# A change to a kernel

A Trainium2 kernel in raw Bass for eight cores. Each change is traced through the code before it is run; then its result is given, and at the end why.

## The inputs

From the reference program:

~~~python
D_MODEL = 1024
BATCH = 8
SEQ = 4096
DEPTH = 2
N_META = 16
BLOCK = 128
N_PAD = BLOCK - N_META
NEG_INF = -1e30
FOX_HEADS = 8
FOX_HEAD_DIM = 64
FOX_WIDTH = FOX_HEADS * FOX_HEAD_DIM
MLA_HEADS = 8
MLA_NOPE_DIM = 64
MLA_ROPE_DIM = 32
MLA_V_DIM = 64
MLA_Q_RANK = 384
MLA_KV_RANK = 256
MLA_WIDTH = MLA_HEADS * MLA_V_DIM
ROPE_THETA = 10000.0
N_EXPERTS = 16
N_GROUPS = 4
EXPERTS_PER_GROUP = N_EXPERTS // N_GROUPS
TOP_K = 2
D_EXPERT = 256
LN_EPS = 1e-5
RMS_EPS = 1e-6
ALPHA = (2 * DEPTH) ** 0.25
BETA = (8 * DEPTH) ** -0.25
OFF_FOX_Q = FOX_WIDTH
OFF_FOX_K = OFF_FOX_Q + FOX_WIDTH
OFF_FOX_V = OFF_FOX_K + FOX_WIDTH
OFF_FOX_F = OFF_FOX_V + FOX_HEADS
OFF_MLA_CQ = OFF_FOX_F + MLA_Q_RANK
OFF_MLA_CKV = OFF_MLA_CQ + MLA_KV_RANK
OFF_MLA_KR = OFF_MLA_CKV + MLA_ROPE_DIM
OFF_G_FOX = OFF_MLA_KR + D_MODEL
IN_COLS = OFF_G_FOX + D_MODEL
SPLITS = (OFF_FOX_Q, OFF_FOX_K, OFF_FOX_V, OFF_FOX_F, OFF_MLA_CQ, OFF_MLA_CKV, OFF_MLA_KR, OFF_G_FOX)
def setup_inputs(seed: int = 0) -> dict:
    key = jax.random.key(seed)
    ks = jax.random.split(key, 24)
    f32 = jnp.float32
    nrm = lambda k, shape, scale: jax.random.normal(k, shape, f32) * scale
    gain = lambda k, shape: 1.0 + 0.02 * jax.random.normal(k, shape, f32)
    return {
        "x": jax.random.normal(ks[0], (BATCH, SEQ, D_MODEL), f32),
        "meta_tokens": nrm(ks[1], (N_META, D_MODEL), 1.0),
        "ln_in_g": gain(ks[2], (D_MODEL,)),
        "ln_in_b": nrm(ks[3], (D_MODEL,), 0.02),
        "w_in": nrm(ks[4], (DEPTH, D_MODEL, IN_COLS), D_MODEL ** -0.5),
        "fox_f_bias": 2.0 + nrm(ks[5], (DEPTH, FOX_HEADS), 0.1),
        "fox_w_o": nrm(ks[6], (DEPTH, FOX_WIDTH, D_MODEL), BETA * FOX_WIDTH ** -0.5),
        "mla_q_norm": gain(ks[7], (DEPTH, MLA_Q_RANK)),
        "mla_w_uq": nrm(ks[8], (DEPTH, MLA_Q_RANK, MLA_HEADS * (MLA_NOPE_DIM + MLA_ROPE_DIM)), MLA_Q_RANK ** -0.5),
        "mla_kv_norm": gain(ks[9], (DEPTH, MLA_KV_RANK)),
        "mla_w_ukv": nrm(ks[10], (DEPTH, MLA_KV_RANK, MLA_HEADS * (MLA_NOPE_DIM + MLA_V_DIM)), MLA_KV_RANK ** -0.5),
        "mla_w_o": nrm(ks[11], (DEPTH, MLA_WIDTH, D_MODEL), BETA * MLA_WIDTH ** -0.5),
        "w_out": nrm(ks[12], (DEPTH, D_MODEL, D_MODEL), BETA * D_MODEL ** -0.5),
        "ln1_g": gain(ks[13], (DEPTH, D_MODEL)),
        "ln1_b": nrm(ks[14], (DEPTH, D_MODEL), 0.02),
        "router_w": nrm(ks[15], (D_MODEL, N_EXPERTS), D_MODEL ** -0.5),
        "router_b": nrm(ks[16], (N_EXPERTS,), 0.01),
        "w_gate": nrm(ks[17], (DEPTH, N_EXPERTS, D_MODEL, D_EXPERT), D_MODEL ** -0.5),
        "w_up": nrm(ks[18], (DEPTH, N_EXPERTS, D_MODEL, D_EXPERT), D_MODEL ** -0.5),
        "w_down": nrm(ks[19], (DEPTH, N_EXPERTS, D_EXPERT, D_MODEL), BETA * D_EXPERT ** -0.5),
        "ln2_g": gain(ks[20], (DEPTH, D_MODEL)),
        "ln2_b": nrm(ks[21], (DEPTH, D_MODEL), 0.02),
    }
~~~

## The kernel

This version passes the check below. Parts that the changes do not touch are left out, as marked.

~~~python
import numpy as np
import concourse.bass as bass
import concourse.mybir as mybir
from concourse.bass_utils import run_bass_kernel_spmd
F32 = mybir.dt.float32
BF16 = mybir.dt.bfloat16
I32 = mybir.dt.int32
AF = mybir.ActivationFunctionType
ALU = mybir.AluOpType
AX = mybir.AxisListType
D = 1024
KC = 8
SEQ = 4096
NMETA = 16
NPAD = 112
T = SEQ + 128
NT = T // 128
# ... lines 18 to 21 left out
MT = (2 * T + NE * (MS - 1)) // MS
TP = 4352
XROWS = NE * TP
WROW = 2 * KC * DE + 2 * D
CR_EOFF, CR_KD, CR_THR, CR_IOTA, CR_LT = 0, 16, 32, 49, 49 + MT
CR_N = 49 + MT + 256
IN_COLS = 4264
ALPHA = (2 * DEPTH) ** 0.25
# ... lines 30 to 35 stand in the diff
class Op:
    __slots__ = ("eng", "meth", "args", "kw", "dma", "idx", "marked", "waits", "dsem", "dval", "ticket")
    def __init__(self, eng, meth, args, kw, dma):
        self.eng, self.meth, self.args, self.kw, self.dma = eng, meth, args, kw, dma
# ... lines 40 to 43 left out
class Rec:
    ENGS = ("pe", "act", "dve", "pool", "sp")
    NQ = 12
    def __init__(self):
        self.ops = {e: [] for e in self.ENGS}
        self.state = {}
        self.seen = {e: {p: -1 for p in self.ENGS} for e in self.ENGS}
# ... lines 51 to 54 left out
    def _st(self, key):
        buf, sub = key if isinstance(key, tuple) else (key, None)
        d = self.state.setdefault(buf, {})
        return buf, sub, d
    def _deps(self, reads, writes):
        deps = []
        for key in reads:
            buf, sub, d = self._st(key)
            subs = list(d.keys()) if sub is None else [s for s in (sub, None) if s in d]
# ... lines 64 to 69 stand in the diff
            for s in subs:
                if d[s][0] is not None:
                    deps.append(d[s][0])
                deps.extend(d[s][1])
        return deps
    def _update(self, op, reads, writes):
        for key in reads:
            buf, sub, d = self._st(key)
            if sub is None:
                for s in list(d.keys()):
                    d[s][1].append(op)
                d.setdefault(None, [None, []])
                if op not in d[None][1]:
                    d[None][1].append(op)
            else:
                d.setdefault(sub, [None, []])[1].append(op)
        for key in writes:
            buf, sub, d = self._st(key)
            if sub is None:
# ... lines 89 to 92 left out
    def op(self, eng, meth, *args, r=(), w=(), dma=False, final=False, **kw):
# ... lines 94 to 96 left out
        if self.pending.get(eng):
            o.waits.extend(self.pending[eng])
            self.pending[eng] = []
        for dpo in self._deps(r, w):
            if dpo is o:
                continue
            if dpo.dma:
# ... lines 104 to 107 left out
                o.waits.append(dpo)
            else:
# ... lines 110 to 115 left out
                o.waits.append(dpo)
        if dma:
# ... lines 118 to 122 left out
            if prev > 0 and self.seen_dma[eng].get(o.dsem, 0) < prev:
                self.seen_dma[eng][o.dsem] = prev
                o.waits.append(("dma", o.dsem, prev))
# ... lines 126 to 157 left out
    def replay(self, nc, sems, dsems):
# ... lines 159 to 165 left out
        with nc.Block() as block:
            for e in self.ENGS:
                ops = self.ops[e]
                last = (e == "sp")
# ... lines 170 to 191 left out
class K:
# ... lines 193 to 199 left out
    def dram_in(self, name, shape, dt=F32):
        h = self.nc.dram_tensor(name, list(shape), dt, kind="ExternalInput")
        self.inp[name] = h
        return h.ap()
    def dram_out(self, name, shape, dt=F32):
        return self.nc.dram_tensor(name, list(shape), dt, kind="ExternalOutput").ap()
    def dram(self, name, shape, dt):
        return self.nc.dram_tensor(name, list(shape), dt).ap()
    def sb(self, name, shape, dt):
        return self._at(name, shape, dt, "persist")
    def _at(self, name, shape, dt, region):
# ... lines 211 to 213 left out
        if region == "persist":
            off = self.sb_off
            self.sb_off += nbytes
            assert self.ph_off is None, "persistent alloc after phase alloc"
        else:
            if self.ph_off is None:
                self.ph_off = self.sb_off
            off = self.ph_off
# ... lines 222 to 225 left out
    def psb(self, name, shape, dt):
        return self._at(name, shape, dt, "phase")
# ... lines 228 to 232 left out
    def pe(self, meth, *a, **k):
        return self.R.op("pe", meth, *a, **k)
    def act(self, meth, *a, **k):
        return self.R.op("act", meth, *a, **k)
    def dve(self, meth, *a, **k):
        return self.R.op("dve", meth, *a, **k)
    def pool(self, meth, *a, **k):
        return self.R.op("pool", meth, *a, **k)
    def dma(self, out, in_, r=(), w=(), cast=False, final=False):
        eng = "pool" if cast else "sp"
        return self.R.op(eng, "dma_start", out=out, in_=in_, r=r, w=w, dma=True, final=final)
# ... lines 244 to 253 left out
def setup(k):
    nc = k.nc
    C = Ctx()
    k.C = C
    C.x = k.dram_in("x", [T, D])
    C.ln_in_g = k.dram_in("ln_in_g", [D]); C.ln_in_b = k.dram_in("ln_in_b", [D])
    C.w_in = k.dram_in("w_in", [DEPTH, D, IN_COLS])
    C.fox_f_bias = k.dram_in("fox_f_bias", [DEPTH, 8])
    C.fox_w_o = k.dram_in("fox_w_o", [DEPTH, 512, D])
    C.mla_q_norm = k.dram_in("mla_q_norm", [DEPTH, 384])
    C.mla_w_uq = k.dram_in("mla_w_uq", [DEPTH, 384, 768])
    C.mla_kv_norm = k.dram_in("mla_kv_norm", [DEPTH, 256])
    C.mla_w_ukv = k.dram_in("mla_w_ukv", [DEPTH, 256, 1024])
    C.mla_w_o = k.dram_in("mla_w_o", [DEPTH, 512, D])
    C.w_out = k.dram_in("w_out", [DEPTH, D, D])
    C.ln1_g = k.dram_in("ln1_g", [DEPTH, D]); C.ln1_b = k.dram_in("ln1_b", [DEPTH, D])
    C.router_w = k.dram_in("router_w", [D, NE]); C.router_b = k.dram_in("router_b", [NE])
    C.w_moe = k.dram_in("w_moe", [DEPTH, NE, 128, WROW])
# ... lines 272 to 279 stand in the diff
    C.c_pcol = k.dram_in("c_pcol", [128, 1])
    C.c_ones8 = k.dram_in("c_ones8", [8, T])
    C.c_cs = k.dram_in("c_cs", [128, T])
    C.out = k.dram_out("out", [SEQ, D])
    C.H = [k.dram("Hs%d" % i, [T, D], F32) for i in range(2)]
    C.WB = [k.dram("WB%d" % i, [NE * 128, WROW], BF16) for i in range(DEPTH)]
    C.XG = k.dram("XG", [XROWS, D], BF16)
# ... lines 287 to 294 stand in the diff
    C.identb = k.sb("identb", [128, 128], BF16)
    C.utb = k.sb("utb", [128, 128], BF16)
    C.onesb = k.sb("onesb", [128, 128], BF16)
    C.padcol = k.sb("padcol", [128, 1], F32)
    C.rowm = k.sb("rowm", [128, NT, NE], F32)
    C.gate = k.sb("gate", [128, NT, 2], F32)
    C.yidx = k.sb("yidx", [128, NT, 2], I32)
    C.xrow = k.sb("xrow", [128, NT, 2], I32)
    C.run = k.sb("run", [128, 5, NE], F32)
    C.nhalf = k.sb("nhalf", [128, 2], F32)
    k.pool("memset", C.nhalf[:], -0.5, w=["nhalf"])
    k.pool("memset", C.onesb[:], 1.0, w=["onesb"])
    k.dma(C.utb[:], C.c_ut, w=["utb"], cast=True)
    for row in (64, 65, 66):
        k.dma(C.QTf[:, row, :], C.c_ones8, w=[("QTf", "ones%d" % row)], cast=True)
    k.dma(C.KTf[:, 67, :], C.c_ones8, w=[("KTf", "ones")], cast=True)
    k.dma(C.identb[:], C.c_ident, w=["identb"], cast=True)
    k.dma(C.padcol[:], C.c_padcol, w=["padcol"])
    return C
NLN = 4
def alloc_ln(k, hb=True, n=NLN):
    C = k.C
    C.lnx = [k.psb("lnx%d" % i, [128, D], F32) for i in range(n)]
    C.hb = [k.psb("hb%d" % i, [128, D], BF16) for i in range(n)] if hb else None
    C.lst = [k.psb("lst%d" % i, [128, 12], F32) for i in range(n)]
    C.lmv = [k.psb("lmv%d" % i, [128, 8], F32) for i in range(n)]
    C.gbc = k.psb("gbc", [128, D], F32); C.bbc = k.psb("bbc", [128, D], F32)
    C.ln_pending = []
def load_ln_params(k, g1d, b1d, scale=None):
    C = k.C
# ... lines 325 to 329 left out
def ln_flush(k, keep=0):
    C = k.C
    while len(C.ln_pending) > keep:
        C.ln_pending.pop(0)()
def ln_gen(k, items, emit, scale=1.0):
    C = k.C
# ... lines 336 to 338 left out
    for part in (items[:half], items[half:]):
        for (s, i) in part:
            x, st, mv, X, ST, MV = names(s)
# ... lines 342 to 345 left out
    for (s, i) in items:
        x, st, mv, X, ST, MV = names(s)
# ... lines 348 to 350 left out
    for (s, i) in items:
        x, st, mv, X, ST, MV = names(s)
        k.dve("scalar_tensor_tensor", out=mv[:, 5:6], in0=mv[:, 0:1], scalar=-1.0, in1=mv[:, 4:5],
              op0=ALU.mult, op1=ALU.mult, r=[MV], w=[MV])
    for (s, i) in items:
        x, st, mv, X, ST, MV = names(s)
        k.act("activation", out=x[:], in_=x[:], func=AF.Identity, scale=mv[:, 4:5], bias=mv[:, 5:6], r=[X, MV], w=[X])
    yield
    for (s, i) in items:
        x, st, mv, X, ST, MV = names(s)
        k.dve("tensor_tensor", out=x[:], in0=x[:], in1=C.gbc[:], op=ALU.mult, r=[X, "gbc"], w=[X])
    yield
    for (s, i) in items:
        x, st, mv, X, ST, MV = names(s)
# ... lines 365 to 369 left out
def emit_hT(k, dst, dname):
    C = k.C
    def emit(s, i):
# ... lines 373 to 375 left out
        def deferred():
            bk = 6 + (i % 2)
            pst = C.bank[bk][:].bitcast(BF16)
            for kc in range(KC):
                k.pe("transpose", out=pst[:, kc * 128:(kc + 1) * 128], in_=hb[:, kc * 128:(kc + 1) * 128],
                     identity=C.identb[:], r=[HB, "identb"], w=[("bank", bk)])
# ... lines 382 to 385 left out
def emit_rows(k, dst, dname):
    C = k.C
    def emit(s, i):
        x, X = C.lnx[s], ("lnx", s)
        k.act("activation", out=C.hT[:, i, :, :].rearrange("p k t -> p (k t)"), in_=x[:], func=AF.Copy, scale=1.0 / ALPHA,
# ... lines 391 to 394 left out
    C = k.C
# ... lines 396 to 399 left out
    C = k.C
# ... lines 401 to 403 left out
def load_combine(k, Hin, hin_name, n):
    C = k.C
    yb = [[k.psb("yb%d_%d" % (a, b), [128, D], F32) for b in range(2)] for a in range(n)]
    cnt = [0]
    def load(s, i):
# ... lines 409 to 413 left out
        for j in range(2):
            k.dve("scalar_tensor_tensor", out=C.lnx[s][:], in0=yb[q][j][:], scalar=C.gate[:, i, j:j + 1], in1=C.lnx[s][:],
                  op0=ALU.mult, op1=ALU.add, r=[("yb", (q, j)), ("gate", i // 4), ("lnx", s)], w=[("lnx", s)])
# ... lines 417 to 426 stand in the diff
    k.new_phase()
    win = C.w_in[l].rearrange("(kc p) c -> p kc c", p=128)
    wv = k.psb("wv", [128, KC, 512], BF16)
    wcqf = k.psb("wcqf", [128, KC, 392], BF16)
# ... lines 431 to 437 stand in the diff
    junk = k.psb("junk", [128, 384], BF16)
    cqn = [k.psb("cqn%d" % i, [128, 640], BF16) for i in range(2)]
    gq = k.psb("gq", [128, 8], F32)
    z_all = k.psb("z_all", [128, NT, 8], F32)
# ... lines 442 to 445 left out
    augT = k.psb("augT", [32, T], BF16)
    stg = [k.psb("stg%d" % i, [128, 512], BF16) for i in range(3)]
    rt = [k.psb("rt%d" % i, [128, 512], F32) for i in range(2)]
    lf_all = k.psb("lf_all", [128, NT, 8], F32)
    carry = k.psb("carry", [128, NT, 8], F32)
    aug_all = k.psb("aug_all", [128, NT, 32], F32)
    hb_all = k.psb("hb_all", [128, NT, 8], BF16)
    cs = k.psb("cs", [128, T], F32)
# ... lines 454 to 460 left out
    k.dma(wv[:], win[:, :, OV:OV + 512], w=["wv"], cast=True)
    k.dma(wcqf[:], win[:, :, OF:OF + 392], w=["wcqf"], cast=True)
    k.dma(wckv[:], win[:, :, OCKV:OCKV + 256], w=["wckv"], cast=True)
    k.dma(wkr[:], win[:, :, OKR:OKR + 32], w=["wkr"], cast=True)
    k.dma(fbias[:], bcast_row(C.fox_f_bias[l], 8), w=["fbias"])
    for kc in range(3):
# ... lines 467 to 475 stand in the diff
        s_ = i % 2
        tc = slice(i * 128, (i + 1) * 128)
        b0 = 3 * s_
        for (bk, w_, wn, ncol) in ((b0, wv, "wv", 512), (b0 + 1, wcqf, "wcqf", 392), (b0 + 2, wckv, "wckv", 256)):
            for kc in range(KC):
                k.pe("matmul", C.bank[bk][:, 0:ncol], lhsT=C.hT[:, i, kc, :], rhs=w_[:, kc, :], start=(kc == 0), stop=(kc == KC - 1),
                     r=[("hT", i), wn], w=[("bank", bk)])
    def chain_tile(i):
        s_ = i % 2
        tc = slice(i * 128, (i + 1) * 128)
        b0 = 3 * s_
        bv, ba, bb = C.bank[b0], C.bank[b0 + 1], C.bank[b0 + 2]
# ... lines 488 to 494 stand in the diff
        cq = cqn[s_]; CQ = ("cqn", s_)
        k.dve("tensor_scalar", out=cq[:, 0:384], in0=ba[:, 8:392], scalar1=m[:, 6:7], scalar2=None, op0=ALU.mult, r=[M, ("bank", b0 + 1)], w=[CQ])
        k.dve("tensor_scalar", out=cq[:, 384:640], in0=bb[:, 0:256], scalar1=m[:, 7:8], scalar2=None, op0=ALU.mult, r=[M, ("bank", b0 + 2)], w=[CQ])
        pst = C.bank[6 + s_][:].bitcast(BF16)
        for j in range(5):
            k.pe("transpose", out=pst[:, j * 128:(j + 1) * 128], in_=cq[:, j * 128:(j + 1) * 128], identity=C.identb[:],
                 r=[CQ, "identb"], w=[("bank", 6 + s_)])
        k.act("activation", out=cqnT[:, :, tc], in_=pst[:, 0:384].rearrange("p (k t) -> p k t", k=3), func=AF.Copy,
              r=[("bank", 6 + s_)], w=[("cqnT", i)])
        k.act("activation", out=ckvnT[:, :, tc], in_=pst[:, 384:640].rearrange("p (k t) -> p k t", k=2), func=AF.Copy,
              r=[("bank", 6 + s_)], w=[("ckvnT", i)])
    pend_chain = []
    def stepA_push(i):
        mm_tile(i)
        if pend_chain:
            chain_tile(pend_chain.pop(0))
        pend_chain.append(i)
# ... lines 512 to 519 left out
    for i0 in range(0, NT, NLN):
        tiles = list(range(i0, min(NT, i0 + NLN)))
# ... lines 522 to 562 left out
        bk = 2 + (i0 // 4) % 2
# ... lines 564 to 579 left out
        s_ = c % 2
# ... lines 581 to 585 left out
        for gi, (g0, n) in enumerate(GROUPS):
# ... lines 587 to 598 left out
    for gi, (g0, n) in enumerate(GROUPS):
# ... lines 600 to 624 left out
    for h in range(8):
        for gi, (g0, n) in enumerate(GROUPS):
# ... lines 627 to 629 left out
            for kc in range(3):
                k.pe("matmul", C.bank[bA][0:96, 0:n], lhsT=wuq[:, kc, h * 96:(h + 1) * 96], rhs=cqnT[:, kc, g0:g0 + n], start=(kc == 0), stop=(kc == 2),
                     r=["wuq", "cqnT"], w=[("bank", bA)])
            for kc in range(3):
                k.pe("matmul", C.bank[bB][0:96, 0:n], lhsT=wuqR[:, kc, h * 96:(h + 1) * 96], rhs=cqnT[:, kc, g0:g0 + n], start=(kc == 0), stop=(kc == 2),
                     r=["wuqR", "cqnT"], w=[("bank", bB)])
            for kc in range(2):
                k.pe("matmul", C.bank[bC][0:64, 0:n], lhsT=wukv[:, kc, h * 64:(h + 1) * 64], rhs=ckvnT[:, kc, g0:g0 + n], start=(kc == 0), stop=(kc == 1),
                     r=["wukv", "ckvnT"], w=[("bank", bC)])
            k.act("activation", out=qs[0:64, 0:n], in_=C.bank[bA][0:64, 0:n], func=AF.Copy, r=[("bank", bA)], w=[QS])
            k.dve("tensor_tensor", out=rt[0][64:96, 0:n], in0=C.bank[bA][64:96, 0:n], in1=cs[64:96, g0:g0 + n], op=ALU.mult, r=[("bank", bA), "cs"], w=[("rt", 0)])
            k.dve("tensor_tensor", out=rt[1][64:96, 0:n], in0=C.bank[bB][64:96, 0:n], in1=cs[96:128, g0:g0 + n], op=ALU.mult, r=[("bank", bB), "cs"], w=[("rt", 1)])
            k.dve("tensor_tensor", out=qs[64:96, 0:n], in0=rt[0][64:96, 0:n], in1=rt[1][64:96, 0:n], op=ALU.add, r=[("rt", 0), ("rt", 1)], w=[QS])
            k.dma(C.QTm[h, :, g0:g0 + n], qs[0:96, 0:n], r=[QS], w=[("QTm", (h, gi))])
            ks = stg[cnt % 3]; KS = ("stg", cnt % 3)
            cnt += 1
            k.act("activation", out=ks[0:64, 0:n], in_=C.bank[bC][0:64, 0:n], func=AF.Copy, r=[("bank", bC)], w=[KS])
            k.dma(C.KTm[h, 0:64, g0:g0 + n], ks[0:64, 0:n], r=[KS], w=[("KTm", (h, gi, "n"))])
    for i in range(NT):
        s_ = i % 2
        tc = slice(i * 128, (i + 1) * 128)
        bk = 6 + s_
# ... lines 652 to 771 stand in the diff
    alloc_ln(k, hb=False)
    load_ln_params(k, C.ln1_g[l], C.ln1_b[l], scale=ALPHA)
    rt = Router(k)
    emit = emit_rows(k, Hout, hout_name)
    win = C.w_in[l].rearrange("(kc p) c -> p kc c", p=128)
# ... lines 777 to 784 stand in the diff
    fwo = C.fox_w_o[l].rearrange("(m p) c -> p m c", p=128)
    mwo = C.mla_w_o[l].rearrange("(m p) c -> p m c", p=128)
    for c in range(KC):
        cs_ = slice(c * 128, (c + 1) * 128)
        k.dma(wgf[:, :, cs_], win[:, :, OGF + c * 128:OGF + (c + 1) * 128], w=[("wgf", c)], cast=True)
        k.dma(wgm[:, :, cs_], win[:, :, OGM + c * 128:OGM + (c + 1) * 128], w=[("wgm", c)], cast=True)
        k.dma(wof[:, :, cs_], fwo[:, :, cs_], w=[("wof", c)], cast=True)
        k.dma(wom[:, :, cs_], mwo[:, :, cs_], w=[("wom", c)], cast=True)
# ... lines 793 to 811 stand in the diff
            cc += 1
            cs_ = slice(c * 128, (c + 1) * 128)
            for kc in range(KC):
                k.pe("matmul", C.bank[b0][:, 0:n], lhsT=wgf[:, kc, cs_], rhs=C.hT[:, g0 // 128:(g0 + n) // 128, kc, :], start=(kc == 0), stop=(kc == KC - 1),
                     r=[("wgf", c)] + hk, w=[("bank", b0)])
            for kc in range(KC):
# ... lines 818 to 828 stand in the diff
                  r=[("bank", b0 + 2), ("sg", q_)], w=[("tt", q_)])
            k.dve("tensor_tensor", out=tt[q_ + 1][:, 0:n], in0=C.bank[b0 + 3][:, 0:n], in1=sg[q_ + 1][:, 0:n], op=ALU.mult,
                  r=[("bank", b0 + 3), ("sg", q_ + 1)], w=[("tt", q_ + 1)])
            k.pool("tensor_tensor", out=mT[:, c, 0:n], in0=tt[q_][:, 0:n], in1=tt[q_ + 1][:, 0:n], op=ALU.add,
# ... lines 833 to 836 left out
            if lngen[0] is not None:
                if next(lngen[0], "done") == "done":
                    lngen[0] = None
        if lngen[0] is not None:
# ... lines 841 to 843 left out
        items = list(enumerate(tiles))
        for j in range(max(len(tiles), len(prev))):
            if j < len(tiles):
# ... lines 847 to 849 left out
                for half in range(2):
                    bk = 2 * (j % 2) + half
                    for kc in range(KC):
                        k.pe("matmul", C.bank[bk][:, 0:512], lhsT=mT[:, kc, j * 128:(j + 1) * 128], rhs=wo[:, kc, half * 512:(half + 1) * 512],
                             start=(kc == 0), stop=(kc == KC - 1), r=["mT", "wo"], w=[("bank", bk)])
# ... lines 855 to 860 stand in the diff
                rt.logits(prev[j - 1], j - 1)
        if prev:
            rt.logits(prev[-1], len(prev) - 1)
# ... lines 864 to 870 left out
    for j, i in enumerate(prev):
# ... lines 872 to 876 left out
class Router:
    def __init__(self, k):
        self.k = k
        C = k.C
# ... lines 881 to 889 left out
        self.pend = None
# ... lines 891 to 894 left out
    def transpose(self, i, j):
        k, C = self.k, self.k.C
        bk = 6 + (i % 2)
        pst = C.bank[bk][:].bitcast(BF16)
# ... lines 899 to 905 left out
        k, C = self.k, self.k.C
# ... lines 907 to 910 left out
        k, C = self.k, self.k.C
# ... lines 912 to 937 left out
        self.pend = tiles
# ... lines 939 to 941 left out
        k, C = self.k, self.k.C
# ... lines 943 to 945 left out
    def rank(self):
        if self.pend is None:
            return
        k, C = self.k, self.k.C
        tiles = self.pend
        self.pend = None
        n = len(tiles)
        N = n * NE
        i0, gi = tiles[0], tiles[0] // 4
# ... lines 955 to 985 left out
    C = k.C
# ... lines 987 to 1032 left out
def phase4(k, l):
    C = k.C
# ... lines 1035 to 1048 left out
        s_ = t % NB
        k.gather(xg[s_][:].rearrange("p two k c -> p (two k c)"), xv, xidx[:, t:t + 1], r=["xidx", "XG"], w=[("xg", s_)])
        k.gather(wt[s_][:], C.WB[l], widx[:, t:t + 1], r=["widx", "WB"], w=[("wm", s_)])
    def trans(t):
        s_ = t % NB
        for sub in range(2):
            bk = 6 + sub
            pst = C.bank[bk][:].bitcast(BF16)
# ... lines 1057 to 1065 left out
        s_ = t % NB
        q_ = t % 2
        for (bk, o) in ((0, 0), (1, KC * DE)):
# ... lines 1069 to 1076 left out
    def down(t):
        s_ = t % NB
# ... lines 1079 to 1093 left out
        k.dma(yv[t], ys[q_][:].rearrange("p two d -> p (two d)"), r=[("ys", (q_, 0)), ("ys", (q_, 1))], w=[("YG", t)])
# ... lines 1095 to 1107 left out
def final_ln(k, l, Hin, hin_name):
    C = k.C
# ... lines 1110 to 1114 left out
    for b0 in range(1, NT, 4):
        items = [(((b0 - 1) // 4 % 2) * 4 + j, b0 + j) for j in range(4)]
        for s_, i in items:
            load(s_, i)
        for _ in ln_gen(k, items, emit):
            pass
# ... lines 1121 to 1127 stand in the diff
        else:
            phase1(k, l, C.ln2_g[l - 1], C.ln2_b[l - 1], lambda kk: load_combine(kk, C.H[1], "H1", 2), C.H[0], "H0")
        attention(k, ATT, l)
# ... lines 1131 to 1143 left out
    R.replay(nc, sems, dsems)
def host_consts():
    c = {}
# ... lines 1147 to 1156 stand in the diff
    pos = (np.arange(T) - NPAD).astype(np.float32)
    ang = pos[None, :] * inv[np.arange(128) % 16][:, None]
    cs = np.cos(ang).astype(np.float32)
    sn = np.sin(ang).astype(np.float32)
    sel_sin = ((np.arange(128) // 32) % 2 == 1)[:, None]
    c["c_cs"] = np.where(sel_sin, sn, cs).astype(np.float32)
    c["c_ones8"] = np.ones((8, T), np.float32)
    row = np.zeros(CR_N, np.float32)
    row[CR_EOFF:CR_EOFF + NE] = np.arange(NE) * TP
    ii = np.arange(4)[:, None]; jj = np.arange(4)[None, :]
    row[CR_KD:CR_KD + 16] = np.where(jj > ii, 0.0, np.where(jj < ii, 1e-37, 1.0)).reshape(-1)
    row[CR_THR:CR_THR + 17] = np.arange(17) * MS
    row[CR_IOTA:CR_IOTA + MT] = np.arange(MT)
    row[CR_LT:CR_LT + 256] = (np.arange(NE)[None, :] <= np.arange(NE)[:, None]).reshape(-1)
    c["c_row"] = row
    pcol = np.arange(128, dtype=np.float32)[:, None]
    c["c_pcol"] = pcol
    return c
def make_in_maps(inputs):
    x = np.asarray(inputs["x"], np.float32)
    meta = np.asarray(inputs["meta_tokens"], np.float32)
    shared = {}
    for name in ["ln_in_g", "ln_in_b", "w_in", "fox_f_bias", "fox_w_o", "mla_q_norm", "mla_w_uq",
                 "mla_kv_norm", "mla_w_o", "w_out", "ln1_g", "ln1_b", "router_w", "router_b", "ln2_g", "ln2_b"]:
        shared[name] = np.ascontiguousarray(np.asarray(inputs[name], np.float32))
    wkv = np.asarray(inputs["mla_w_ukv"], np.float32).reshape(DEPTH, 256, 8, 2, 64)
    shared["mla_w_ukv"] = np.ascontiguousarray(
        np.concatenate([wkv[:, :, :, 0, :].reshape(DEPTH, 256, 512), wkv[:, :, :, 1, :].reshape(DEPTH, 256, 512)], axis=2))
    wm = np.empty((DEPTH, NE, 128, WROW), np.float32)
    for o, nm, kc, f in ((0, "w_gate", KC, DE), (KC * DE, "w_up", KC, DE), (2 * KC * DE, "w_down", 2, D)):
# ... lines 1187 to 1209 left out
~~~

## The check

Each version is built for the chip and then run in the instruction-level simulator with its race detector on. The run must end, and the outputs must be finite and agree with the reference within bounds. A version can fail by a data race, a semaphore race, a deadlock, NaN or inf, wrong values, a read of memory that it has not written, or a refusal by the build. The simulator fills memory that was never written with NaN and refuses most reads of bytes that still belong to an earlier tile. The race detector takes semaphore waits and drains, with what follows from them, as order. Queue order serves between TensorE's matmuls and transposes, except in the row-tile case below; on another engine it does not order a compute instruction's write after an earlier compute instruction's read, whatever the distance. It also counts as data races, when nothing orders them, two engines on one PSUM bank and 32-partition quadrant, reads included; two matmuls from different row tiles of one tiling mode into one bank and quadrant; and two Pool instructions in which different Q7 cores both read or both write the same 16 partitions, the cores being counted from each operand's start partition. A wait on an engine's compute instruction covers its earlier compute instructions. Most reads of SBUF or PSUM bytes last written under another tensor's name are refused, padding included.

## Change 1, to the kernel above

~~~diff
--- before.py
+++ after.py
@@ -30,6 +30,7 @@
 LN_EPS = 1e-5
 RMS_EPS = 1e-6
 NEG = -30000.0
+VW = 65
 GROUPS = [(g * 512, min(512, T - g * 512)) for g in range((T + 511) // 512)]
 AGROUPS = [(0, 128)] + [(128 + 512 * g, 512) for g in range(8)]
 OQ, OK_, OV, OF, OCQ, OCKV, OKR, OGF, OGM = 0, 512, 1024, 1536, 1544, 1928, 2184, 2216, 3240
@@ -64,6 +65,8 @@
             for s in subs:
                 if d[s][0] is not None:
                     deps.append(d[s][0])
+                if buf == "bank":
+                    deps.extend(d[s][1])
         for key in writes:
             buf, sub, d = self._st(key)
             subs = list(d.keys()) if sub is None else [s for s in (sub, None) if s in d]
@@ -272,8 +275,6 @@
     C.ln2_g = k.dram_in("ln2_g", [DEPTH, D]); C.ln2_b = k.dram_in("ln2_b", [DEPTH, D])
     C.c_ident = k.dram_in("c_ident", [128, 128])
     C.c_cmask = k.dram_in("c_cmask", [128, 128])
-    C.c_pmask = k.dram_in("c_pmask", [128, 512])
-    C.c_cmask0 = k.dram_in("c_cmask0", [128, 128])
     C.c_ut = k.dram_in("c_ut", [128, 128])
     C.c_padcol = k.dram_in("c_padcol", [128, 1])
     C.c_row = k.dram_in("c_row", [CR_N])
@@ -287,8 +288,8 @@
     C.YG = k.dram("YG", [MT * MS, D], F32)
     C.QTf = k.dram("QTf", [8, 68, T], BF16); C.KTf = k.dram("KTf", [8, 68, T], BF16)
     C.QTm = k.dram("QTm", [8, 96, T], BF16); C.KTm = k.dram("KTm", [8, 96, T], BF16)
-    C.Vf = k.dram("Vf", [8, 128, NT, 128], BF16); C.Vm = k.dram("Vm", [8, 128, NT, 128], BF16)
-    C.OTf = k.dram("OTf", [128, 4, T], BF16); C.OTm = k.dram("OTm", [128, 4, T], BF16)
+    C.Vf = k.dram("Vf", [4, 128, NT, 2 * VW], BF16); C.Vm = k.dram("Vm", [4, 128, NT, 2 * VW], BF16)
+    C.OR = k.dram("OR", [T, D], BF16)
     C.psall = k.ps("psall", [128, 8, 512], F32)
     C.bank = [C.psall[:, i, :] for i in range(8)]
     C.hT = k.sb("hT", [128, NT, KC, 128], BF16)
@@ -417,10 +418,14 @@
     return load
 def evac_v(k, src_bank_ap, vst, s, bankkey, dst_dram, i):
     C = k.C
-    sv = src_bank_ap.rearrange("p (m two d) -> p m two d", two=2, d=64)
-    k.act("activation", out=vst[:, :, 0, 0:64], in_=sv[:, :, 0, :], func=AF.Copy, r=[bankkey], w=[("vst", s)])
-    k.dve("tensor_copy", out=vst[:, :, 1, 64:128], in_=sv[:, :, 1, :], r=[bankkey], w=[("vst", s)])
-    k.dma(dst_dram[:, :, i, :].rearrange("h p d -> p h d"), vst[:].rearrange("p m two d -> p (m two) d"),
+    sv = src_bank_ap.rearrange("p (h d) -> p h d", d=64)
+    if i == 0:
+        k.dve("tensor_scalar", out=vst[:, :, 0:64], in0=sv, scalar1=C.padcol[:, 0:1], scalar2=None, op0=ALU.mult,
+              r=[bankkey, "padcol"], w=[("vst", s)])
+    else:
+        k.act("activation", out=vst[:, 0:4, 0:64], in_=sv[:, 0:4, :], func=AF.Copy, r=[bankkey], w=[("vst", s)])
+        k.dve("tensor_copy", out=vst[:, 4:8, 0:64], in_=sv[:, 4:8, :], r=[bankkey], w=[("vst", s)])
+    k.dma(dst_dram[:, :, i, :].rearrange("m p c -> p m c"), vst[:].rearrange("p (m two) d -> p m (two d)", two=2),
           r=[("vst", s)], w=[("V", i)])
 def phase1(k, l, ln_g, ln_b, make_load, Hout, hout_name):
     C = k.C
@@ -431,7 +436,7 @@
     wckv = k.psb("wckv", [128, KC, 256], BF16)
     wt = [k.psb("wt%d" % i, [128, KC, 128], BF16) for i in range(2)]
     wkr = k.psb("wkr", [128, KC, 32], BF16); wkrR = k.psb("wkrR", [128, KC, 32], BF16)
-    vst = [k.psb("vst%d" % i, [128, 4, 2, 128], BF16) for i in range(2)]
+    vst = [k.psb("vst%d" % i, [128, 8, VW], BF16) for i in range(3)]
     cqnT = k.psb("cqnT", [128, 3, T], BF16); ckvnT = k.psb("ckvnT", [128, 2, T], BF16)
     fbias = k.psb("fbias", [128, 8], F32)
     sm = [k.psb("sm%d" % i, [128, 64], F32) for i in range(2)]
@@ -467,9 +472,10 @@
         k.dma(gq[:, kc:kc + 1], C.mla_q_norm[l][kc * 128:(kc + 1) * 128].rearrange("(p o) -> p o", o=1), w=["gq"])
     for kc in range(2):
         k.dma(gq[:, 4 + kc:5 + kc], C.mla_kv_norm[l][kc * 128:(kc + 1) * 128].rearrange("(p o) -> p o", o=1), w=["gq"])
-    for s_ in range(2):
-        k.pool("memset", vst[s_][:, :, 0, 64:128], 1.0, w=[("vst", s_)])
-        k.pool("memset", vst[s_][:, :, 1, 0:64], 1.0, w=[("vst", s_)])
+    for s_ in range(3):
+        k.pool("memset", vst[s_][:], 1.0, w=[("vst", s_)])
+    k.dve("tensor_scalar", out=vst[2][:], in0=vst[2][:], scalar1=C.padcol[:, 0:1], scalar2=None, op0=ALU.mult,
+          r=["padcol", ("vst", 2)], w=[("vst", 2)])
     k.dve("tensor_scalar", out=wkrR[:, :, 0:16], in0=wkr[:, :, 16:32], scalar1=-1.0, scalar2=None, op0=ALU.mult, r=["wkr"], w=["wkrR"])
     k.dve("tensor_copy", out=wkrR[:, :, 16:32], in_=wkr[:, :, 0:16], r=["wkr"], w=["wkrR"])
     def mm_tile(i):
@@ -488,7 +494,8 @@
         m = sm[s_]; M = ("sm", s_)
         k.act("activation", out=junk[:, 0:384], in_=ba[:, 8:392], func=AF.Square, scale=384 ** -0.5, accum_out=m[:, 0:1], r=[("bank", b0 + 1)], w=[M, "junk"])
         k.act("activation", out=junk[:, 0:256], in_=bb[:, 0:256], func=AF.Square, scale=256 ** -0.5, accum_out=m[:, 1:2], r=[("bank", b0 + 2)], w=[M, "junk"])
-        evac_v(k, bv[:, 0:512], vst[s_], s_, ("bank", b0), C.Vf, i)
+        vs = s_ if i else 2
+        evac_v(k, bv[:, 0:512], vst[vs], vs, ("bank", b0), C.Vf, i)
         k.dve("tensor_tensor", out=z_all[:, i, :], in0=ba[:, 0:8], in1=fbias[:], op=ALU.add, r=[("bank", b0 + 1), "fbias"], w=[("z_all", i)])
         k.pool("tensor_scalar", out=m[:, 2:4], in0=m[:, 0:2], scalar1=1.0, scalar2=RMS_EPS, op0=ALU.mult, op1=ALU.add, r=[M], w=[M])
         k.pool("tensor_tensor", out=m[:, 6:8], in0=m[:, 2:4], in1=C.nhalf[:, 0:2], op=ALU.pow, r=[M, "nhalf"], w=[M])
@@ -652,120 +659,157 @@
         for kc in range(2):
             k.pe("matmul", C.bank[bk][:, 0:512], lhsT=ckvnT[:, kc, tc], rhs=wukv[:, kc, 512:1024], start=(kc == 0), stop=(kc == 1),
                  r=["wukv", ("ckvnT", i)], w=[("bank", bk)])
-        evac_v(k, C.bank[bk][:, 0:512], vst[s_], s_, ("bank", bk), C.Vm, i)
+        vs = s_ if i else 2
+        evac_v(k, C.bank[bk][:, 0:512], vst[vs], vs, ("bank", bk), C.Vm, i)
+def att_units(g0, n):
+    qb0 = g0 // 128
+    nq = n // 128
+    if nq == 1:
+        return [[(j, qb0, 0, 128 * j, True) for j in range(2)]]
+    us = []
+    for kb in range(qb0):
+        for j in range(2):
+            us.append([(j, kb, 0, 0, False)])
+    for j in range(2):
+        us.append([(j, qb0, 0, 0, True)])
+    for j in range(2):
+        us.append([(j, qb0 + 1, 1, 0, True), (j, qb0 + 3, 3, 384, True)])
+    us.append([(j, qb0 + 2, 2, 256 * j, True) for j in range(2)])
+    return us
 def attention(k, calls, l):
     C = k.C
     k.new_phase()
     DKM = max(c[3] for c in calls)
+    NS = 3
     qT = [k.psb("qT%d" % i, [DKM, 2, T], BF16) for i in range(2)]
     kT = [k.psb("kT%d" % i, [DKM, 2, T], BF16) for i in range(2)]
-    vv = [k.psb("vv%d" % i, [128, 2, NT, 128], BF16) for i in range(2)]
-    pb = [k.psb("pb%d" % i, [128, 2, 512], BF16) for i in range(2)]
-    rr = [k.psb("rr%d" % i, [128, 512], F32) for i in range(2)]
-    osb = [k.psb("osb%d" % i, [128, 512], F32) for i in range(2)]
-    pb.append(k.psb("pb2", [128, 2, 512], BF16))
-    ost = [k.psb("ost%d" % i, [128, 512], BF16) for i in range(6)]
+    vv = [k.psb("vv%d" % i, [128, NT, 2 * VW], BF16) for i in range(2)]
+    pb = [k.psb("pb%d" % i, [128, 3, 512], BF16) for i in range(NS)]
+    zb = k.psb("zb", [128, 128], BF16)
+    k.dve("memset", zb[:], 0.0, w=["zb"])
+    zr = [k.psb("zr%d" % i, [128, 8], F32) for i in range(3)]
+    ost = [k.psb("ost%d" % i, [128, 4, 2, 64], BF16) for i in range(3)]
     C.cmask = k.psb("cmask", [128, 128], BF16)
-    C.pmask = k.psb("pmask", [128, 512], BF16)
-    C.cmask0 = k.psb("cmask0", [128, 128], BF16)
     k.dma(C.cmask[:], C.c_cmask, w=["cmask"], cast=True)
-    k.dma(C.pmask[:], C.c_pmask, w=["pmask"], cast=True)
-    k.dma(C.cmask0[:], C.c_cmask0, w=["cmask0"], cast=True)
     if l == 0:
         zt = k.psb("zt", [128, D], BF16)
         k.dve("memset", zt[:], 0.0, w=["zt"])
-    ocnt = [0]
-    step = 0
-    pend = []
-    def drain(keep):
-        while len(pend) > keep:
-            f, post = pend.pop(0)
-            f()
-            if post is not None:
-                post()
     NHP = 4 * len(calls)
     def load_pair(hpg, part=None):
-        QT, KT, V, Dk, scale, OT, nm = calls[hpg // 4]
+        QT, KT, V, Dk, scale, co = calls[hpg // 4]
         s_ = hpg % 2
         n_ = 0
         for j in range(2):
             h = 2 * (hpg % 4) + j
             for (dst, src, rk, wk) in ((qT[s_][0:Dk, j, :], QT[h], ["QTf", "QTm"], ("qT", s_)),
-                                       (kT[s_][0:Dk, j, :], KT[h], ["KTf", "KTm"], ("kT", s_)),
-                                       (vv[s_][:, j, :, :], V[h], ["V"], ("vv", s_))):
+                                       (kT[s_][0:Dk, j, :], KT[h], ["KTf", "KTm"], ("kT", s_))):
                 if part is None or part == n_:
                     k.dma(dst, src, r=rk, w=[wk])
                 n_ += 1
+        if part is None or part == n_:
+            k.dma(vv[s_][:], V[hpg % 4], r=["V"], w=[("vv", s_)])
+    ocnt = [0]
+    def post(hpg, gi):
+        g0, n = AGROUPS[gi]
+        nq = n // 128
+        co = calls[hpg // 4][5] + (hpg % 4) * 128
+        oc = ocnt[0] % 3
+        ocnt[0] += 1
+        for j in range(2):
+            o3 = C.bank[6 + j][:, 0:nq * VW].rearrange("p (q c) -> p q c", c=VW)
+            z = zr[oc][:, 4 * j:4 * j + nq]
+            ZK = ("zr", (oc, j))
+            if gi == 0:
+                k.dve("tensor_scalar", out=z, in0=o3[:, :, 64], scalar1=1e-30, scalar2=None, op0=ALU.max, r=[("bank", 6 + j)], w=[ZK])
+                k.dve("reciprocal", out=z, in_=z, r=[ZK], w=[ZK])
+            else:
+                k.dve("reciprocal", out=z, in_=o3[:, :, 64], r=[("bank", 6 + j)], w=[ZK])
+            k.dve("tensor_tensor", out=ost[oc][:, 0:nq, j, :], in0=o3[:, :, 0:64], in1=z.unsqueeze(2).broadcast_to([128, nq, 64]), op=ALU.mult,
+                  r=[("bank", 6 + j), ZK], w=[("ost", (oc, j))])
+        k.dma(C.OR[g0:g0 + n, co:co + 128].rearrange("(q p) c -> p q c", p=128), ost[oc][:, 0:nq].rearrange("p q j d -> p q (j d)"),
+              r=[("ost", (oc, 0)), ("ost", (oc, 1))], w=[("OR", (hpg, gi))])
+    units = []
+    for hpg in range(NHP):
+        for gi, (g0, n) in enumerate(AGROUPS):
+            us = att_units(g0, n)
+            seen = set()
+            for ui, u in enumerate(us):
+                first = []
+                for (j, kb, qt, off, diag) in u:
+                    first.append(j not in seen)
+                    seen.add(j)
+                units.append((hpg, gi, u, first, ui == len(us) - 1, ui == 0))
+    steps = []
+    cur = []
+    for un in units:
+        if cur and (len(cur) == 3 or cur[0][0] // 4 != un[0] // 4 or un[1] == 0 or cur[-1][1] == 0):
+            steps.append(cur)
+            cur = []
+        cur.append(un)
+    steps.append(cur)
+    def background(hpg, gi):
+        if 2 <= gi <= 6 and hpg + 1 < NHP:
+            load_pair(hpg + 1, gi - 2)
+        if gi in (4, 8):
+            e = 2 * hpg + (gi == 8)
+            gate = [("ost", ((ocnt[0] - 1) % 3, 0))]
+            k.dma(C.WB[l][e * 128:(e + 1) * 128, :].rearrange("p (a b) -> (p a) b", b=2048),
+                  C.w_moe[l, e].rearrange("p (a b) -> (p a) b", b=2048), r=gate, w=[("WB", (l, e))], cast=True)
+            if l == 0:
+                k.dma(C.XG[e * TP:(e + 1) * TP, :].rearrange("(p a) d -> p a d", p=128),
+                      zt[:].unsqueeze(1).broadcast_to([128, TP // 128, D]), r=["zt"] + gate, w=[("XG", ("z", e))])
+    def qk(si):
+        st = steps[si]
+        base = 3 * (si % 2)
+        for b, (hpg, gi, u, first, last, newg) in enumerate(st):
+            Dk = calls[hpg // 4][3]
+            s_ = hpg % 2
+            g0, n = AGROUPS[gi]
+            bk = base + b
+            for (j, kb, qt, off, diag) in u:
+                w_ = n - qt * 128 if not (qt == 2) else 256
+                if n == 128:
+                    w_ = 128
+                k.pe("matmul", C.bank[bk][:, off:off + w_], lhsT=kT[s_][0:Dk, j, kb * 128:(kb + 1) * 128],
+                     rhs=qT[s_][0:Dk, j, g0 + qt * 128:g0 + qt * 128 + w_], start=True, stop=not diag,
+                     r=[("kT", s_), ("qT", s_)], w=[("bank", bk)])
+                if diag:
+                    k.pe("matmul", C.bank[bk][:, off:off + 128], lhsT=C.identb[:], rhs=C.cmask[:], start=False, stop=True,
+                         r=["identb", "cmask"], w=[("bank", bk)])
+    def expo(si):
+        st = steps[si]
+        base = 3 * (si % 2)
+        nb = len(st)
+        w_ = 256 if st[0][1] == 0 else 512
+        k.act("activation", out=pb[si % NS][:, 0:nb, 0:w_], in_=C.psall[:, base:base + nb, 0:w_], func=AF.Exp, scale=calls[st[0][0] // 4][4],
+              r=[("bank", base + b) for b in range(nb)], w=[("pb", si % NS)])
+    def pv(si):
+        st = steps[si]
+        for b, (hpg, gi, u, first, last, newg) in enumerate(st):
+            s_ = hpg % 2
+            g0, n = AGROUPS[gi]
+            nq = n // 128
+            qb0 = g0 // 128
+            for (j, kb, qt, off, diag), fst in zip(u, first):
+                if fst:
+                    k.pe("matmul", C.bank[6 + j][:, 0:nq * VW], lhsT=zb[:], rhs=vv[s_][:].rearrange("p i c -> p (i c)")[:, 0:nq * VW],
+                         start=True, stop=False, r=["zb", ("vv", s_)], w=[("bank", 6 + j)])
+                for q in range(qt, nq):
+                    c0 = off + (q - qt) * 128
+                    k.pe("matmul", C.bank[6 + j][:, q * VW:(q + 1) * VW], lhsT=pb[si % NS][:, b, c0:c0 + 128],
+                         rhs=vv[s_][:, kb, j * VW:(j + 1) * VW], start=False, stop=(kb == qb0 + (2 if nq == 4 else 0) and q == nq - 1),
+                         r=[("pb", si % NS), ("vv", s_)], w=[("bank", 6 + j)])
+            if last:
+                post(hpg, gi)
+                background(hpg, gi)
     load_pair(0)
-    for hpg in range(NHP):
-        QT, KT, V, Dk, scale, OT, nm = calls[hpg // 4]
-        hp = hpg % 4
-        s_ = hpg % 2
-        for gi, (g0, n) in enumerate(AGROUPS):
-            if 2 <= gi <= 7 and hpg + 1 < NHP:
-                load_pair(hpg + 1, gi - 2)
-            if gi in (4, 8):
-                e = 2 * hpg + (gi == 8)
-                k.dma(C.WB[l][e * 128:(e + 1) * 128, :].rearrange("p (a b) -> (p a) b", b=2048),
-                      C.w_moe[l, e].rearrange("p (a b) -> (p a) b", b=2048),
-                      r=[("ost", (2 * (ocnt[0] - 1)) % 6)], w=[("WB", (l, e))], cast=True)
-                if l == 0:
-                    k.dma(C.XG[e * TP:(e + 1) * TP, :].rearrange("(p a) d -> p a d", p=128),
-                          zt[:].unsqueeze(1).broadcast_to([128, TP // 128, D]),
-                          r=["zt", ("ost", (2 * (ocnt[0] - 1)) % 6)], w=[("XG", ("z", e))])
-            qb0 = g0 // 128
-            nkb = qb0 + n // 128
-            ob = 6
-            def make_pv(pkb, plo, pnn, psl, last, s_=s_):
-                def f():
-                    for j in range(2):
-                        k.pe("matmul", C.bank[ob + j][:, plo:plo + pnn], lhsT=vv[s_][:, j, pkb, :], rhs=pb[psl][:, j, 0:pnn],
-                             start=(pkb == 0), stop=last, r=[("vv", s_), ("pb", psl)], w=[("bank", ob + j)])
-                return f
-            def make_post(hp=hp, gi=gi, g0=g0, n=n, OT=OT, nm=nm):
-                def post():
-                    slots = []
-                    for j in range(2):
-                        r_ = rr[j]; RR = ("rr", j)
-                        if j == 0:
-                            po, pz = slice(0, 64), slice(64, 128)
-                        else:
-                            po, pz = slice(64, 128), slice(0, 64)
-                        k.dve("tensor_copy", out=osb[j][po, 0:n], in_=C.bank[ob + j][po, 0:n], r=[("bank", ob + j)], w=[("osb", j)])
-                        k.dve("tensor_copy", out=r_[po, 0:n], in_=C.bank[ob + j][pz, 0:n], r=[("bank", ob + j)], w=[RR])
-                        slots.append((j, r_, RR, po))
-                    oc = ocnt[0] % 3
-                    ocnt[0] += 1
-                    for (j, r_, RR, po) in slots:
-                        h = 2 * hp + j
-                        os_ = ost[2 * oc + j]; OS = ("ost", 2 * oc + j)
-                        k.dve("reciprocal", out=r_[po, 0:n], in_=r_[po, 0:n], r=[RR], w=[RR])
-                        k.dve("tensor_tensor", out=os_[po, 0:n], in0=osb[j][po, 0:n], in1=r_[po, 0:n], op=ALU.mult, r=[("osb", j), RR], w=[OS])
-                        k.dma(OT[po, hp, g0:g0 + n], os_[po, 0:n], r=[OS], w=[(nm, (h, gi))])
-                return post
-            for kb in range(nkb):
-                lo = max(0, kb * 128 - g0)
-                nn = n - lo
-                sl_ = step % 3
-                step += 1
-                diag = kb >= qb0
-                for j in range(2):
-                    bk = 2 * sl_ + j
-                    k.pe("matmul", C.bank[bk][:, 0:nn], lhsT=kT[s_][0:Dk, j, kb * 128:(kb + 1) * 128], rhs=qT[s_][0:Dk, j, g0 + lo:g0 + n],
-                         start=True, stop=not (diag or kb == 0), r=[("kT", s_), ("qT", s_)], w=[("bank", bk)])
-                    if kb == 0:
-                        k.pe("matmul", C.bank[bk][:, 0:nn], lhsT=C.identb[:], rhs=C.pmask[:, 0:nn], start=False, stop=not diag,
-                             r=["identb", "pmask"], w=[("bank", bk)])
-                    if diag:
-                        cm = C.cmask0 if kb == 0 else C.cmask
-                        k.pe("matmul", C.bank[bk][:, 0:128], lhsT=C.identb[:], rhs=cm[:], start=False, stop=True,
-                             r=["identb", "cmask", "cmask0"], w=[("bank", bk)])
-                k.act("activation", out=pb[sl_][:, :, 0:nn], in_=C.psall[:, 2 * sl_:2 * sl_ + 2, 0:nn], func=AF.Exp, scale=scale,
-                      r=[("bank", 2 * sl_), ("bank", 2 * sl_ + 1)], w=[("pb", sl_)])
-                last = (kb == nkb - 1)
-                pend.append((make_pv(kb, lo, nn, sl_, last), make_post() if last else None))
-                drain(2)
-    drain(0)
+    ns = len(steps)
+    for si in range(ns):
+        qk(si)
+        expo(si)
+        if si >= 1:
+            pv(si - 1)
+    pv(ns - 1)
 def phase3(k, l, Hin, hin_name, Hout, hout_name):
     C = k.C
     k.new_phase()
@@ -777,8 +821,8 @@
     wgf = k.psb("wgf", [128, KC, D], BF16); wgm = k.psb("wgm", [128, KC, D], BF16)
     wof = k.psb("wof", [128, 4, D], BF16); wom = k.psb("wom", [128, 4, D], BF16)
     wo = k.psb("wo", [128, KC, D], BF16)
-    otf = [k.psb("otf%d" % i, [128, 4, 512], BF16) for i in range(2)]
-    otm = [k.psb("otm%d" % i, [128, 4, 512], BF16) for i in range(2)]
+    orow = [k.psb("orow%d" % i, [128, D], BF16) for i in range(4)]
+    oT = k.psb("oT", [128, 8, 512], BF16)
     mT = k.psb("mT", [128, KC, 512], BF16)
     sg = [k.psb("sg%d" % i, [128, 512], BF16) for i in range(4)]
     tt = [k.psb("tt%d" % i, [128, 512], F32) for i in range(4)]
@@ -793,19 +837,26 @@
     k.dma(wo[:], C.w_out[l].rearrange("(kc p) c -> p kc c", p=128), w=["wo"], cast=True)
     cc = 0
     lngen = [None]
-    def load_ot(gi_):
-        g0_, n_ = GROUPS[gi_]
-        k.dma(otf[gi_ % 2][:, :, 0:n_], C.OTf[:, :, g0_:g0_ + n_], r=["OTf"], w=[("otf", gi_ % 2)])
-        k.dma(otm[gi_ % 2][:, :, 0:n_], C.OTm[:, :, g0_:g0_ + n_], r=["OTm"], w=[("otm", gi_ % 2)])
+    def load_or(i):
+        k.dma(orow[i % 4][:], C.OR[i * 128:(i + 1) * 128, :], r=["OR"], w=[("orow", i % 4)])
+    def o_trans(i):
+        pst = C.bank[4][:].bitcast(BF16)
+        for m in range(8):
+            k.pe("transpose", out=pst[:, m * 128:(m + 1) * 128], in_=orow[i % 4][:, m * 128:(m + 1) * 128], identity=C.identb[:],
+                 r=[("orow", i % 4), "identb"], w=[("bank", 4)])
+        k.act("activation", out=oT[:, :, (i % 4) * 128:(i % 4 + 1) * 128], in_=pst.rearrange("p (m t) -> p m t", m=8), func=AF.Copy,
+              r=[("bank", 4)], w=["oT"])
+        if i + 4 < NT:
+            load_or(i + 4)
+    for i in range(4):
+        load_or(i)
+    for i in range(4):
+        o_trans(i)
     prev = []
     for gi, (g0, n) in enumerate(GROUPS):
         s_ = gi % 2
         tiles = list(range(g0 // 128, (g0 + n) // 128))
         hk = [("hT", i) for i in tiles]
-        if gi == 0:
-            load_ot(0)
-        if gi + 1 < len(GROUPS):
-            load_ot(gi + 1)
         for c in range(KC):
             b0 = 4 * (cc % 2)
             q_ = 2 * (cc % 2)
@@ -818,11 +869,11 @@
                 k.pe("matmul", C.bank[b0 + 1][:, 0:n], lhsT=wgm[:, kc, cs_], rhs=C.hT[:, g0 // 128:(g0 + n) // 128, kc, :], start=(kc == 0), stop=(kc == KC - 1),
                      r=[("wgm", c)] + hk, w=[("bank", b0 + 1)])
             for m in range(4):
-                k.pe("matmul", C.bank[b0 + 2][:, 0:n], lhsT=wof[:, m, cs_], rhs=otf[s_][:, m, 0:n], start=(m == 0), stop=(m == 3),
-                     r=[("wof", c), ("otf", s_)], w=[("bank", b0 + 2)])
+                k.pe("matmul", C.bank[b0 + 2][:, 0:n], lhsT=wof[:, m, cs_], rhs=oT[:, m, 0:n], start=(m == 0), stop=(m == 3),
+                     r=[("wof", c), "oT"], w=[("bank", b0 + 2)])
             for m in range(4):
-                k.pe("matmul", C.bank[b0 + 3][:, 0:n], lhsT=wom[:, m, cs_], rhs=otm[s_][:, m, 0:n], start=(m == 0), stop=(m == 3),
-                     r=[("wom", c), ("otm", s_)], w=[("bank", b0 + 3)])
+                k.pe("matmul", C.bank[b0 + 3][:, 0:n], lhsT=wom[:, m, cs_], rhs=oT[:, 4 + m, 0:n], start=(m == 0), stop=(m == 3),
+                     r=[("wom", c), "oT"], w=[("bank", b0 + 3)])
             k.act("activation", out=sg[q_][:, 0:n], in_=C.bank[b0][:, 0:n], func=AF.Sigmoid, r=[("bank", b0)], w=[("sg", q_)])
             k.act("activation", out=sg[q_ + 1][:, 0:n], in_=C.bank[b0 + 1][:, 0:n], func=AF.Sigmoid, r=[("bank", b0 + 1)], w=[("sg", q_ + 1)])
             k.dve("tensor_tensor", out=tt[q_][:, 0:n], in0=C.bank[b0 + 2][:, 0:n], in1=sg[q_][:, 0:n], op=ALU.mult,
@@ -855,6 +906,8 @@
                     hs = slice(half * 512, (half + 1) * 512)
                     k.dve("scalar_tensor_tensor", out=C.lnx[ls][:, hs], in0=C.lnx[ls][:, hs], scalar=ALPHA, in1=C.bank[bk][:, 0:512],
                           op0=ALU.mult, op1=ALU.add, r=[("lnx", ls), ("bank", bk)], w=[("lnx", ls)])
+            if g0 // 128 + 4 + j < NT:
+                o_trans(g0 // 128 + 4 + j)
             if j < len(prev):
                 rt.transpose(prev[j], j)
             if j > 0 and j - 1 < len(prev):
@@ -1121,7 +1174,7 @@
 def build():
     k = K()
     C = setup(k)
-    ATT = [(C.QTf, C.KTf, C.Vf, 68, 1.0, C.OTf, "OTf"), (C.QTm, C.KTm, C.Vm, 96, 96 ** -0.5, C.OTm, "OTm")]
+    ATT = [(C.QTf, C.KTf, C.Vf, 68, 1.0, 0), (C.QTm, C.KTm, C.Vm, 96, 96 ** -0.5, 512)]
     for l in range(DEPTH):
         if l == 0:
             phase1(k, l, C.ln_in_g, C.ln_in_b, load_x, C.H[0], "H0")
@@ -1147,10 +1200,6 @@
     c["c_ident"] = np.eye(128, dtype=np.float32)
     kk = np.arange(128)[:, None]; qq = np.arange(128)[None, :]
     c["c_cmask"] = np.where(kk > qq, NEG, 0.0).astype(np.float32)
-    cm0 = np.where(kk > qq, NEG, 0.0).astype(np.float32)
-    cm0[NPAD, :NPAD] = 0.0
-    c["c_cmask0"] = cm0
-    c["c_pmask"] = np.where(np.broadcast_to(kk, (128, 512)) < NPAD, NEG, 0.0).astype(np.float32)
     c["c_ut"] = (kk <= qq).astype(np.float32)
     c["c_padcol"] = (np.arange(128) >= NPAD).astype(np.float32)[:, None]
     inv = (10000.0 ** (-np.arange(16, dtype=np.float32) / 16)).astype(np.float32)
~~~

### Trace

1. The diff, hunk by hunk.
 - `VW = 65`: 64 value columns plus one ones column per head.
 - `_deps`: a read of a `"bank"` key now also depends on that bank's earlier readers.
 - `setup`: `c_pmask` and `c_cmask0` go; `Vf`/`Vm` become `[4,128,NT,130]`; `OTf`/`OTm` become row-major `OR [T,1024]`.
 - `evac_v`: multiplies by `padcol` for tile 0, else splits heads 0-3 on ScalarE and 4-7 on VectorE.
 - `phase1`: three `vst` slots; slot 2 is pad-masked and serves tile 0 only.
 - `attention`: units, steps of three banks (0-2 or 3-5), one exp per step, PV with queries on partitions into banks 6 and 7, seeded by a `zb` matmul.
 - `phase3`: `orow` (4 slots) and `oT`, with transposes through bank 4.
 - `build` and `host_consts`: call tuples with column offsets; masks dropped.

2. `_deps`. Does the new edge order ScalarE and VectorE reads of one bank? In `chain_tile(0)`, ScalarE's Square reads bank `b0+1`, and VectorE's `z_all` reads the same bank. Previously ScalarE's V copy shared the `("vst", s)` key with VectorE's and ordered the two. For tile 0 that copy is now VectorE-only, so the old wait is gone. `if buf == "bank": deps.extend(d[s][1])` replaces it. Every edge points to an earlier recorded op, so no cycle of waits is added.

3. `vst`. Who writes slot 2 before its first DMA? Pool memsets all `[128,8,65]`, then VectorE multiplies in place by `padcol`; both carry `("vst", 2)`. `evac_v` writes columns 0:64, so column 64 stays 0 for pad rows 0-111 and 1 for 112-127. The slot serves tile 0 of both Vf and Vm. Slots 0 and 1 keep 1.0 in column 64. In the DMA, head h = 2m+two lands at `V[m, p, i, two*65+d]`, and `vv[s_][:, kb, j*VW:(j+1)*VW]` picks head j. Shapes are [128,4,130] on both sides.

4. Units. Group 0 has n=128: `[(0,0,0,0,True),(1,0,0,128,True)]`, 256 columns. Group 1 has qb0=1: kb 0 for both j, full 512; the diagonal block kb 1; then kb 2 with 384 columns plus kb 4 with 128 at offset 384; then kb 3, 256 columns for each j. The last group has qb0=29, so 58 full units, then 2+2+1, reaching kb 32 = NT-1. Each unit fills exactly 512 columns, so exp over `0:w_` reads only written PSUM. A step flushes around `gi == 0`, so widths 256 and 512 never mix; it also flushes at the call boundary, so scale is uniform.

5. Does the second `start=True` in a bank spoil the first product? For kb 2, the 384-column matmul starts, its mask matmul accumulates into 0:128 at once, and only afterwards does kb 4's matmul start at 384. The Trainium skill's PSUM page says first_mm clears bits for the whole bank, not data. No later accumulation touches 0:384, so the products survive. The same holds for the two 256-column parts.

6. PV accumulation. Four query slices share bank 6+j, 260 fp32 columns, 1040 B. Starting each would clear the others' bits. Instead `lhsT=zb`, `start=True` writes zeros over `0:nq*VW` and sets all bits; later matmuls use `start=False`. `first` is computed per j, true for the first unit of each group. `zb` is memset under its own key, and the rhs `vv` is loaded and finite, so the seed is 0. Slice q of kb uses `c0 = off+(q-qt)*128`: for kb qb0+3, q=3, c0=384, inside the written `pb`. The last unit holds both j, so `post` follows all products of banks 6 and 7.

7. Do unmasked pad keys yield inf times 0? Their scores pass exp unmasked now. MLA scores are ordinary dot products times 96^-0.5. For Fox the forget term should fall with distance, though the lines building `aug_all` are left out. The causal mask still adds -30000 on diagonal blocks. Nothing printed makes a pad score large, and V and the ones column are zero there, so pads drop out of both sums.

8. Pad queries 0-111 see only zero V, so their denominator is 0. `scalar1=1e-30, op0=ALU.max` before reciprocal gives 0·1e30 = 0, finite. Removing `cm0[NPAD, :NPAD]` is thus covered. Only group 0 holds pad queries, and only it takes this branch.

9. Operands in `post`. `o3[:, :, 64]` is one PSUM input; the multiply has PSUM `in0` and a broadcast SBUF `in1`, so at most one tensor comes from PSUM. The output is bf16 in SBUF. The `zr` and `ost` keys are per (oc, j), and the DMA reads both `ost` keys before reuse three groups later. VectorE's own write after read on `zr` uses the same keyed recording; the filtering lines 110 to 115 are left out.

10. Rotation. qk(si) takes banks 3*(si%2), last read by expo(si-2), whose read is keyed. `pb[si % 3]` is written at si and was last read by pv(si-3), already recorded. PE writes to 6 or 7 after `post` wait on VectorE's reads by key. Five loads for hpg+1 go out at gi 2..6 (four q/k parts, then vv as part 4), after hpg-1's last pv and before hpg+1's first qk.

11. Output path. `OR` column co+j*64+d, with co = 128·hp (+512 for MLA), equals h*64+d. After transposition `oT[:, m]` holds rows 128m..128m+127, matching "(m p) c" of `wof`; `oT[:, 4+m]` matches `wom`. `phase3` reads `"OR"` after `k.new_phase()`, whose barrier waits for every store DMA.

12. `o_trans`. Tiles 0-3 are done beforehand, loading 4-7. After group 0's c loop, `g0//128+4+j` does 4-7 into slots 0-3. Group 7 (tiles 28-31) does tile 32 at j=0; 33 is refused by `< NT`. Group 8 reads slot 0 only. Does overwriting `oT` race the matmuls? All c-loop reads carry `"oT"`, and ScalarE's write waits on them. Bank 4 is keyed too. wo uses banks 0-3 and the router's transpose 6-7; the bank of `rt.logits` is left out, so whether its data sits in bank 4 across an `o_trans` is not visible.

13. Space: two vv fall from 16896 to 8580 B each; vst falls from 4096 to 3120; orow+oT is 16384 B, equal to the four buffers removed. No growth arises.

14. Weighing. The riskiest new access is the four-slice accumulation in banks 6 and 7, closed by the `zb` matmul with `start=True`. The lost ordering at tile 0 is closed by the bank-reader edge. What remains open is the logits bank and the left-out aug lines. The forecast is that the version passes.

Verdict before the run: it passes the check (chance of passing: 80 in 100).

### Result

The version passed the check. It also gave the right result on a Trainium2 chip.

## Why change 1 passed

A near version failed with a data race:

~~~text
PsumBankConflict: PSUM bank conflict (core 0): DVE READ(psall) and the earlier Activation READ(psall) both use PSUM bank 1, partitions 0-31, and nothing orders them: the earlier instruction is Activation instruction #13 and engine DVE is only synchronized with Activation instructions through #10.
Prior Instruction I-46209 : ACT Activation out=[dt.bfloat16@junk_27_69_set:[[384, 128], [1, 384]], dt.float32@sm0_25_67_set:[[64, 128], [1, 1]]] in=[dt.float32@psall_set+520:[[4096, 128], [1, 384]], 0, 0.05103103630798288, 0] func=ActivationFunctionType.Square  update:S[sem_act]++1
[cut]
~~~

From that version to this one:

~~~diff
--- before.py
+++ after.py
@@ -66,4 +66,6 @@
                 if d[s][0] is not None:
                     deps.append(d[s][0])
+                if buf == "bank":
+                    deps.extend(d[s][1])
         for key in writes:
             buf, sub, d = self._st(key)
@@ -684,4 +686,6 @@
     vv = [k.psb("vv%d" % i, [128, NT, 2 * VW], BF16) for i in range(2)]
     pb = [k.psb("pb%d" % i, [128, 3, 512], BF16) for i in range(NS)]
+    zb = k.psb("zb", [128, 128], BF16)
+    k.dve("memset", zb[:], 0.0, w=["zb"])
     zr = [k.psb("zr%d" % i, [128, 8], F32) for i in range(3)]
     ost = [k.psb("ost%d" % i, [128, 4, 2, 64], BF16) for i in range(3)]
@@ -788,8 +792,11 @@
             qb0 = g0 // 128
             for (j, kb, qt, off, diag), fst in zip(u, first):
+                if fst:
+                    k.pe("matmul", C.bank[6 + j][:, 0:nq * VW], lhsT=zb[:], rhs=vv[s_][:].rearrange("p i c -> p (i c)")[:, 0:nq * VW],
+                         start=True, stop=False, r=["zb", ("vv", s_)], w=[("bank", 6 + j)])
                 for q in range(qt, nq):
                     c0 = off + (q - qt) * 128
                     k.pe("matmul", C.bank[6 + j][:, q * VW:(q + 1) * VW], lhsT=pb[si % NS][:, b, c0:c0 + 128],
-                         rhs=vv[s_][:, kb, j * VW:(j + 1) * VW], start=fst and q == qt, stop=(kb == qb0 + q),
+                         rhs=vv[s_][:, kb, j * VW:(j + 1) * VW], start=False, stop=(kb == qb0 + (2 if nq == 4 else 0) and q == nq - 1),
                          r=[("pb", si % NS), ("vv", s_)], w=[("bank", 6 + j)])
             if last:
~~~

The weakest place is tile 0 of `chain_tile` in phase 1. ScalarE's Square reads bank 1 at `ba[:, 8:392]`, and VectorE's `z_all` instruction then reads `ba[:, 0:8]` in the same bank. Both only read, so the old `_deps` gave them no edge.

In the kernel before the change a side effect ordered them. `evac_v` wrote `("vst", s)` on ScalarE, after the Square, and then on VectorE, so VectorE's wait covered the Square too. The new `i == 0` branch of `evac_v` uses VectorE alone, and that wait is gone for tile 0.

`if buf == "bank": deps.extend(d[s][1])` makes a bank read depend on the bank's earlier readers and restores the order.

The near version has the tile-0 branch without those two lines. Its message names the Activation Square as instruction #13, with `psall_set+520`, which is 512 + 8: bank 1, column 8. VectorE was synchronized only through #10. The VectorE instruction is cut off; it is likely the `z_all` add.

The deciding rule, in the message and on the Trainium skill's PSUM page, is that two engines may not be on one bank and 32-partition quadrant at once, reads against reads included.

The trace in hindsight. The forecast was right. Step 2 decided it: it found the wait that left with ScalarE's tile-0 copy, named `z_all` against the Square, and closed the pair with the bank-reader edge.

Step 4's "Each unit fills exactly 512 columns" is false for group 0, whose single unit fills 256, as the same step says earlier.

Step 7 rested on the left-out `aug_all` lines, step 9 on left-out lines 110 to 115, and step 12 left the logits bank open. For the checked inputs the passing run settles all three: no inf from pad keys, no race on `zr`, no clash on bank 4.

To carry over. When a branch moves a shared evacuation onto one engine, list the waits that the other engine's part supplied by accident, and check that ScalarE and VectorE reads of one PSUM bank are still ordered, even though neither writes it.
